# A change to a kernel

A Trainium2 kernel in Tile. Each change is traced through the code before it is run; then its result is given, and at the end why.

## The inputs

From the reference program:

~~~python
D_MODEL = 1024
BATCH = 1
SEQ = 256
DEPTH = 1
CHUNK = 64
Q_BLOCK = 128
HEAD_DIM = 64
D_MIX = D_MODEL
SB_HEADS = 8
SB_WIDTH = SB_HEADS * HEAD_DIM
RW_WIDTH = D_MIX - SB_WIDTH
RW_HEADS = RW_WIDTH // HEAD_DIM
DECAY_LORA = 64
AAA_LORA = 64
GATE_LORA = 128
RW_PROJ = 3 * RW_WIDTH + DECAY_LORA + AAA_LORA + GATE_LORA
PROJ_WIDTH = 3 * SB_WIDTH + RW_PROJ
D_FF = 2816
FFN_HALF = 0.5
RMS_EPS = 1e-6
LNX_EPS = 64e-5
GRID_W = 64
CTX_LEN = 256
A_HEADS = 8
A_KV_HEADS = 2
A_GROUPS = A_HEADS // A_KV_HEADS
B_HEADS = 8
B_KV_HEADS = 2
B_GROUPS = B_HEADS // B_KV_HEADS
WINDOW = 128
BLOCK = 128
ROPE_THETA = 10000.0
CONV_WIDTH = 3
LN_EPS = 1e-5
QK_EPS = 1e-6
N_MOD = 6
DEEPNORM_ALPHA = (2.0 * DEPTH) ** 0.25
DEEPNORM_BETA = (8.0 * DEPTH) ** -0.25
OFF_QA = 0
OFF_KA = OFF_QA + A_HEADS * HEAD_DIM
OFF_VA = OFF_KA + A_KV_HEADS * HEAD_DIM
OFF_QB = OFF_VA + A_KV_HEADS * HEAD_DIM
OFF_KB = OFF_QB + B_HEADS * HEAD_DIM
OFF_VB = OFF_KB + B_KV_HEADS * HEAD_DIM
def setup_inputs(seed=0):
    out = dict(first_inputs(seed))
    for name, value in second_inputs(seed + 1).items():
        if name != "x":
            out[name + "_2"] = value
    return out
def setup_inputs(seed=0):
    import zlib
    import numpy as np
    out = dict(_drawn_inputs(seed))
    spreads = {}
    factors = {'sb_q_norm': 4.313,
     'sb_k_norm': 4.529,
     'rw_w2': 6.397,
     'rw_a0': 4.218,
     'rw_k_k': 5.569,
     'rw_k_a': 3.489,
     'rw_ln_w': 4.018,
     'rw_ln_b': 8.0,
     'norm_ffn2': 3.541,
     'ctx_2': 8.0,
     'c_ctx_2': 5.106,
     'b_mod_2': 6.092,
     'b_in_2': 8.0,
     'attn_sink_2': 8.0,
     'q_norm_g_2': 8.0,
     'k_norm_g_2': 8.0,
     'w_branch_b_2': 3.617,
     'ln1_b_2': 2.872,
     'conv_b_2': 8.0,
     'ln2_b_2': 2.851}
    for name, (base, spread) in spreads.items():
        noise = np.random.default_rng([zlib.crc32(name.encode()), seed]).standard_normal(out[name].shape)
        drawn = base * np.exp(spread * noise) if base else spread * noise
        out[name] = jnp.asarray(drawn.astype(out[name].dtype))
    for name, factor in factors.items():
        out[name] = (out[name] * factor).astype(out[name].dtype)
    return out
~~~

## The kernel

This version passes the check below. Parts that the changes do not touch are left out, as marked.

~~~python
import math
from contextlib import ExitStack
import numpy as np
import concourse.bass as bass
import concourse.tile as tile
from concourse import mybir
F32 = mybir.dt.float32
F32R = mybir.dt.float32r
I32 = mybir.dt.int32
AF = mybir.ActivationFunctionType
ALU = mybir.AluOpType
AX = mybir.AxisListType
D = 1024
DFF = 2816
T = 256
RMS_EPS = 1e-6
# ... lines 17 to 20 left out
class Stream:
    def __init__(self, e, ahead=3, dma_ahead=6):
        self.e, self.ahead, self.dma_ahead = e, ahead, dma_ahead
        self.src, self.raw, self.parts = [], {}, {}
        self.nd = self.ns = 0
        self.pool = set()
    def add(self, ap, kt, cols, use=None):
        self.src.append((ap, kt, cols, use))
        return len(self.src) - 1
    def stage(self):
        self.pool |= set(range(len(self.src), len(self.src) + NPOOL))
    def load(self, i):
        e, nc = self.e, self.e.nc
        while self.nd < len(self.src) and self.nd <= i + self.dma_ahead:
            ap, kt, cols, _ = self.src[self.nd]
# ... lines 36 to 39 left out
    def prefetch(self, i):
        e, nc = self.e, self.e.nc
        self.load(i)
        while self.ns < len(self.src) and self.ns <= i + self.ahead:
            ap, kt, cols, use = self.src[self.ns]
            raw = self.raw.pop(self.ns)
            if use is not None:
# ... lines 47 to 62 left out
def kblock(w, k0, kt, c0, cols):
    return w[k0 * 128:(k0 + kt) * 128, c0:c0 + cols].rearrange("(k p) f -> p k f", p=128)
# ... lines 65 to 68 left out
def rsqrt(e, v, shape, tag, bufs=None):
    nc = e.nc
    if shape[1] == 1:
        vh = e.small.tile(shape, F32, tag=tag + "h", name="rs_h")
        nc.vector.tensor_scalar(vh, v, -0.5, None, op0=ALU.mult)
    s = e.small.tile(shape, I32, tag=tag + "i", name="rs_i", bufs=bufs)
    nc.vector.tensor_scalar(s, v.bitcast(I32), 1, None, op0=ALU.logical_shift_right)
    y = e.small.tile(shape, F32, tag=tag + "y", name="rs_y", bufs=bufs and 2)
    nc.vector.tensor_scalar(y.bitcast(I32), s, -1.0, float(0x5F3759DF), op0=ALU.mult, op1=ALU.add)
    for _ in range(3):
        t = e.small.tile(shape, F32, tag=tag + "t", name="rs_t", bufs=bufs)
        if shape[1] == 1:
            nc.vector.scalar_tensor_tensor(t, y, vh, y, op0=ALU.mult, op1=ALU.mult)
        else:
            nc.vector.tensor_tensor(t, y, y, op=ALU.mult)
            nc.vector.scalar_tensor_tensor(t, t, -0.5, v, op0=ALU.mult, op1=ALU.mult)
        y2 = e.small.tile(shape, F32, tag=tag + "y", name="rs_y", bufs=bufs and 2)
# ... lines 86 to 116 stand in the diff
FF_W = 256
def ff_blocks(e, wg, wu, wd, c_u=0, extra=lambda m: None):
    s = e.stream
    plan = []
    s.stage()
    n = DFF // FF_W
    for m in range(n):
        c = m * FF_W
        g = [s.add(kblock(wg, k, 4, c, FF_W), 4, FF_W) for k in (0, 4)]
        u = [s.add(kblock(wu, k, 4, c_u + c, FF_W), 4, FF_W) for k in (0, 4)]
        cd = {0: (), n - 1: (c - FF_W, c)}.get(m, (c - FF_W,))
        plan.append((g, u, [s.add(kblock(wd, o // 128 + j, 1, 0, D), 1, D) for o in cd for j in range(FF_W // 128)]))
        extra(m)
    return plan
def ffn(e, p, plan, xh, xl, prep, act, done, hook=lambda group: None):
# ... lines 132 to 134 left out
    hs = []
    for gi, (g, u, d) in enumerate(plan):
        hh = p.tile([128, nj, T], F32R, tag="hh", name="hh", bufs=3)
        hl = p.tile([128, nj, T], F32R, tag="hl", name="hl", bufs=3)
        if gi == 0:
            tok = token_first(e, lambda: p.tile([128, FF_W], F32, tag="tok", name="tok"), g, xh, xl, prep)
        ps = [e.psw.tile([128, 2, T], F32, tag="wk", name="ps_gu") for _ in range(nj)]
        for n, bl in enumerate((g, u)):
            if gi == 0 and n == 0:
                continue
            for kb in range(2):
                wh, wl = s.get(bl[kb])
                for k in range(4):
                    for j in range(nj):
                        js = slice(j * 128, (j + 1) * 128)
                        mm3(nc, ps[j][:, n, :], wh[:, k, js], wl[:, k, js],
                            xh[kb][:, k, :], xl[kb][:, k, :], kb + k == 0, kb == 1 and k == 3)
        if gi == 0:
            y = [[e.psa.tile([128, 512], F32, tag="acc", name="y") for _ in range(2)] for _ in range(2)]
# ... lines 154 to 158 left out
        hs += [(hh[:, j, :], hl[:, j, :]) for j in range(nj)]
        last = gi == len(plan) - 1
        if d:
# ... lines 162 to 167 left out
            for j, i, half in order:
                if db[j] is None:
                    db[j] = s.get(d[j])
                wh, wl = db[j]
                fs, ts = slice(half * 512, (half + 1) * 512), slice(i * 128, (i + 1) * 128)
                mm3x(nc, y[i][half], hs[j][0][:, ts], hs[j][1][:, ts], wh[:, 0, fs], wl[:, 0, fs],
# ... lines 174 to 176 left out
            hs = hs[nj:]
        hook(gi)
def token_first(e, tmp, g, xh, xl, prep):
    nc = e.nc
    tok, parts = [], []
    for i in range(2):
        prep(i)
        ps = e.psa.tile([128, FF_W], F32, tag="acc", name="ps_tok")
        ts = slice(i * 128, (i + 1) * 128)
        for kb in range(2):
            if i == 0:
                parts.append(e.stream.get(g[kb]))
            wh, wl = parts[kb]
            for k in range(4):
                mm3x(nc, ps, xh[kb][:, k, ts], xl[kb][:, k, ts], wh[:, k, :], wl[:, k, :],
# ... lines 192 to 196 left out
def mm3x(nc, out, xh, xl, wh, wl, start, stop):
    nc.tensor.matmul(out, xh, wh, start=start, stop=False)
    nc.tensor.matmul(out, xh, wl, start=False, stop=False)
    nc.tensor.matmul(out, xl, wh, start=False, stop=stop)
# ... lines 201 to 210 left out
def make_env(ctx, tc):
# ... lines 212 to 214 left out
    e.small = ctx.enter_context(tc.tile_pool(name="small", bufs=3))
    e.wraw = ctx.enter_context(tc.tile_pool(name="wraw", bufs=WR))
    e.wsp = ctx.enter_context(tc.tile_pool(name="wsp", bufs=WS))
    e.dram = ctx.enter_context(tc.tile_pool(name="dram", bufs=1, space=bass.MemoryType.DRAM))
    e.xp = ctx.enter_context(tc.tile_pool(name="xp", bufs=1))
    e.psa = ctx.enter_context(tc.tile_pool(name="psa", bufs=4, space=bass.MemoryType.PSUM))
    e.psw = ctx.enter_context(tc.tile_pool(name="psw", bufs=4, space=bass.MemoryType.PSUM))
    e.stream = Stream(e)
    return e
def bcast_row(e, pool, row, tag, n=D):
# ... lines 225 to 241 stand in the diff
NB = 21
WB = 2
WIDTH = 3
HS_ = 1
SIDE = 0.7
NPOOL = 4
SIDE2 = 0.9
NT2 = 5
WR = 4
# ... lines 251 to 260 left out
def mix_blocks(e, w_in, w_out):
    s = e.stream
    pl = {}
# ... lines 264 to 266 left out
    pl["wag"] = [s.add(kblock(w_in, k, 4, 3072, 256), 4, 256) for k in (0, 4)]
    pl["rk"] = cols(2048)
    pl["rr"] = cols(1536)
    pl["rv"] = cols(2560)
    pl["q"] = cols(0)
    pl["k"] = cols(512)
    pl["v"] = cols(1024)
    pl["out"] = [s.add(kblock(w_out, k, 1, 0, D), 1, D) for k in range(8)]
    return pl
def proj_tok(e, bl, ps, src):
    kt = 8 // len(bl)
    for b, blk in enumerate(bl):
        wh, wl = e.stream.get(blk)
        for out, (xh, xl, i) in zip(ps, src):
            ts = slice(i * 128, (i + 1) * 128)
            for k in range(b * kt, (b + 1) * kt):
                mm3x(e.nc, out, xh[k // 4][:, k % 4, ts], xl[k // 4][:, k % 4, ts], wh[:, k % kt, :], wl[:, k % kt, :],
                     k == 0, k == 7)
            yield 3 * kt
def proj_feat(e, bl, xh, xl, n, done):
    kt = 8 // len(bl)
    ps = [e.psw.tile([128, T], F32, tag="wk", name="ps_f") for _ in range(n)]
    for b, blk in enumerate(bl):
        wh, wl = e.stream.get(blk)
        for j in range(n):
            js = slice(j * 128, (j + 1) * 128)
            for k in range(b * kt, (b + 1) * kt):
                mm3(e.nc, ps[j], wh[:, k % kt, js], wl[:, k % kt, js], xh[k // 4][:, k % 4, :], xl[k // 4][:, k % 4, :],
# ... lines 295 to 298 left out
def vec_columns(e, a):
# ... lines 300 to 313 left out
    ps = e.psw.tile([128, 32], F32, tag="wk", name="ps_v")
# ... lines 315 to 322 left out
def mix_consts(e, p, a):
# ... lines 324 to 332 left out
    run(vec)
# ... lines 334 to 340 left out
def mix_stage(e, p, x, sts, a, pl, consts):
# ... lines 342 to 344 left out
    def A(name):
        return p.tile([128, 1024], F32, tag="A", name=name, bufs=NA)
    def B(name, n=4):
        return p.tile([128, n, 512 // n], F32, tag="B", name=name, bufs=NB)
    def big(ap, b):
        return ap.rearrange("p (b n) -> p b n", b=b)
    xh, xl = split_tiles(p, "xh", "A", NA), split_tiles(p, "xl", "A", NA)
    early = A("early")
    w2, a2, selT = early[0:65, 0:512], early[64:128, 512:1024], early[0:8, 512:1024]
    for t, src in ((w2[0:64, :], a["rw_w2"][0]), (w2[64:65, :], a["rw_w0"][0:1, :]), (a2, a["rw_a2"][0]), (selT, a["sel"])):
        nc.sync.dma_start(t, src)
# ... lines 356 to 362 stand in the diff
        with e.tc.high_priority(HS_):
            nc.scalar.activation(dst, ps, AF.Copy, scale=e.omu[:, vc:vc + 1])
            nc.vector.scalar_tensor_tensor(dst[:, 1:T], ps[:, 0:T - 1], e.vec[:, V_MU + vc:V_MU + vc + 1], dst[:, 1:T],
                                           op0=ALU.mult, op1=ALU.add)
    def rw_cols(key, n, vc, dst):
        run(proj_feat(e, pl[key], xh, xl, n, lambda j, ps: shifted(ps, vc + j, dst[:, j, :])))
    def sb_cols(key):
        pss = [e.psw.tile([128, 512], F32, tag="wk", name="ps_qk") for _ in range(2)]
        yield from proj_tok(e, pl[key], pss, [(xh, xl, 0), (xh, xl, 1)])
        v = e.small.tile([128, 16], F32, tag="v16", name="v16")
        for i, ps in enumerate(pss):
            t1 = B("t1", 1)[:, 0, :]
            nc.scalar.square(t1, ps)
            nc.vector.reduce_sum(v[:, 8 * i:8 * i + 8], t1.rearrange("p (h d) -> p h d", h=8), axis=AX.X)
        nc.vector.tensor_scalar(v, v, 1.0 / 64, RMS_EPS, op0=ALU.mult, op1=ALU.add)
        rs = rsqrt(e, v, [128, 16], "r16")
        qn = []
        for i, ps in enumerate(pss):
            qn.append(B("qn", 1)[:, 0, :])
            nc.vector.tensor_tensor(qn[i].rearrange("p (h d) -> p h d", h=8), ps.rearrange("p (h d) -> p h d", h=8),
                                    rs[:, 8 * i:8 * i + 8].unsqueeze(2).to_broadcast([128, 8, 64]), op=ALU.mult)
        return qn
    def sb_T(key, qn):
        dst = big(A(key + "T"), 4)
        for i in range(2):
            pt = e.psw.tile([128, 4, 128], F32, tag="wk", name="ps_qkT")
# ... lines 389 to 398 left out
    for j in range(2):
        pt = e.psw.tile([128, T], F32, tag="wk", name="ps_wag")
# ... lines 401 to 406 left out
    psn = e.psa.tile([128, 2, 8], F32, tag="acc", name="ps_n")
# ... lines 408 to 411 left out
    nv = e.small.tile([128, 16], F32, tag="v16", name="nv")
    nc.vector.tensor_scalar(nv, psn.rearrange("p i h -> p (i h)"), 1e-24, None, op0=ALU.max)
    rt = rsqrt(e, nv, [128, 16], "r16")
    rn = p.tile([8, T], F32, name="rn")
    psr = e.psa.tile([8, T], F32, tag="acc", name="ps_rn")
# ... lines 417 to 423 left out
    for i in range(2):
        ps = e.psa.tile([128, 512], F32, tag="acc", name="ps_z")
# ... lines 426 to 428 left out
    for m in range(2):
        ps = e.psa.tile([128, 2, T], F32, tag="acc", name="ps_a")
# ... lines 431 to 442 left out
    PP = [A("PP").rearrange("p (c i s t) -> p c i s t", c=2, i=2, s=2) for _ in range(2)]
    PI = big(A("PI"), 4)
    for c in range(4):
        ps = e.psa.tile([128, 2, 2, 128], F32, tag="acc", name="ps_cs")
# ... lines 447 to 454 left out
    for m in range(2):
        ps = e.psa.tile([128, 2, T], F32, tag="acc", name="ps_b")
# ... lines 457 to 479 left out
    psb = e.psa.tile([128, 2, 8], F32, tag="acc", name="ps_bonus")
# ... lines 481 to 484 left out
    def token_major(src, dst):
        for i in range(2):
            ps = e.psa.tile([128, 4, 128], F32, tag="acc", name="ps_tm")
            for c in range(4):
                nc.tensor.transpose(ps[:, c, :], src(c, i), e.ident)
# ... lines 490 to 493 left out
    XA = [[p.tile([128, 4, 128], F32, tag="B", name="XA", bufs=NB) for _ in range(2)] for _ in range(2)]
# ... lines 495 to 499 left out
                           ps[:, 2 * hg:2 * hg + 2, :].rearrange("p c (h n) -> p c h n", h=2))
    token_major(lambda c, i: PP[c // 2][:, c % 2, i, 1, :], to_xa)
    token_major(feat(bt), to(Bt))
    token_major(feat(kt), to(Kt))
    token_major(feat(xv), to(Vt))
    lnwb = big(A("lnwb"), 2)
    for n, v in enumerate(("rw_ln_w", "rw_ln_b")):
        nc.gpsimd.dma_start(lnwb[:, n, :], a[v][0].partition_broadcast(128))
    yl = big(A("yl"), 2)
# ... lines 509 to 530 stand in the diff
    def side():
        nonlocal osb
        qn = yield from sb_cols("q")
        kn = yield from sb_cols("k")
        qT = sb_T("q", qn)
        yield 4
        sv = big(A("sv"), 2)
        pss = [e.psw.tile([128, 512], F32, tag="wk", name="ps_v") for _ in range(2)]
        yield from proj_tok(e, pl["v"], pss, [(xh, xl, 0), (xh, xl, 1)])
        for i, ps in enumerate(pss):
            nc.scalar.copy(sv[:, i, :], ps)
        kT = sb_T("k", kn)
        yield 4
        osb = big(A("osb"), 2)
        for g in (0, 2):
            yield from stick_pair(e, A, B, g, qT, kT, sv, gain, osb)
        out_tiles()
        out_T(0, 0, 4)
        yield HOLD
# ... lines 550 to 563 stand in the diff
        pass
def alternate(*steps):
    steps = list(steps)
    while steps:
        for t in list(steps):
            n = next(t, None)
            if n is None:
                steps.remove(t)
            else:
                yield n
HOLD = -1
def interleave(main, side, ratio, late=None):
    owed, held, free = 0.0, False, False
    for n in main:
# ... lines 578 to 583 left out
        while owed > 0:
            m = next(side, None)
            if m is None:
# ... lines 587 to 593 left out
def rwkv_stage(e, p, B, A, big, PP, PC, bt, kt, Bt, Kt, Vt, XA, bonus, wag, g2, lnwb, yl):
    nc, c_ = e.nc, e.cst
    HS = [slice(0, 64), slice(64, 128)]
    def bc(m, n, w=128):
        return m.unsqueeze(1).to_broadcast([128, n, w])
    Rh = big(A("Rh"), 4)
    def states(hg, HB, GT):
        M = None
        for n in range(1, 4):
            pc = PC[:, 2 * hg:2 * hg + 2, (n - 1) // 2, (n - 1) % 2:(n - 1) % 2 + 1].to_broadcast([128, 2, 64])
            if n == 1:
                M = HB[0]
            else:
                ps = e.psa.tile([128, 2, 64], F32, tag="acc", name="ps_M")
# ... lines 608 to 617 left out
            cs = slice(n * 64, (n + 1) * 64)
            yq = yl[:, i, :].rearrange("p (c q d) -> p c q d", q=2, d=64)
            for par in range(2):
                ps = e.psa.tile([128, 2, 64], F32, tag="acc", name="ps_y2")
# ... lines 622 to 627 left out
        hs = slice(hg * 256, (hg + 1) * 256)
        def h4(t):
            return t.rearrange("p i (h d) -> p i h d", d=64)
        def s4(t):
            return t.unsqueeze(3).to_broadcast([128, 2, 4, 64])
        yv = yl[:, :, hs]
        pg = e.psa.tile([128, 2, 256], F32, tag="acc", name="ps_g2")
        for i in range(2):
            nc.tensor.matmul(pg[:, i, :], wag[:, 1, i * 128:(i + 1) * 128], g2[:, hs], start=True, stop=True)
        bv = B("bv", 2)
        for i in range(2):
            nc.gpsimd.tensor_tensor(bv[:, i, :].rearrange("p (h d) -> p h d", h=4),
# ... lines 640 to 645 stand in the diff
        nc.vector.tensor_scalar(mean, mean, 1.0 / 64, None, op0=ALU.mult)
        nc.vector.tensor_tensor(h4(yv), h4(yv), s4(mean), op=ALU.subtract)
        yield 4
        s2 = B("s2", 2)
        nc.scalar.square(s2, yv)
        v = e.small.tile([128, 2, 4], F32, tag="vy", name="vy")
# ... lines 652 to 663 stand in the diff
        first = [rwkv_unit(e, p, B, bc, HS, hg, i, PP[hg], PC, bt, kt, Bt, Kt, Vt, XA[i][hg], yl, Rh, HB, GT)
                 for i in range(2)]
        tasks += [(first[0], ()), (first[1], ()), (states(hg, HB, GT), first)]
        last = tasks[-1][0]
    active, ended = [], []
    while tasks or active:
        while tasks and len(active) < WIDTH and all(t in ended for t in tasks[0][1]):
            active.append(tasks.pop(0)[0])
            if active[-1] is last:
                yield HOLD
        for t in list(active):
            n = next(t, None)
            if n is None:
# ... lines 677 to 680 left out
def rwkv_unit(e, p, B, bc, HS, hg, i, PPh, PC, bt, kt, Bt, Kt, Vt, XA, yl, Rh, HB, GT):
    nc, c_ = e.nc, e.cst
    RB, U, AB = (B(n) for n in ("RB", "U", "AB"))
    ts = slice(i * 128, (i + 1) * 128)
# ... lines 685 to 687 left out
    for par in range(2):
        ps = e.psa.tile([128, 2, 2, 128], F32, tag="acc", name="ps_m1")
        for j in range(2):
            nc.tensor.matmul(ps[:, j], bt[HS[par], c0 + j, ts], PPh[HS[par], j, i], start=True, stop=True)
# ... lines 692 to 694 left out
    for par in range(2):
        ps = e.psa.tile([128, 2, 128], F32, tag="acc", name="ps_m3")
        for j in range(2):
            nc.tensor.matmul(ps[:, j, :], PPh[HS[par], j, i, 1, :], bt[HS[par], c0 + j, ts], start=True, stop=True)
# ... lines 699 to 701 left out
    Tm, RK, AK = (B(n) for n in ("Tm", "RK", "AK"))
    nc.gpsimd.tensor_tensor(Tm, AB, bc(c_["m1"], 4), op=ALU.mult)
    nc.gpsimd.tensor_tensor(Tm, Tm, bc(e.ident, 4), op=ALU.add)
    for par in range(2):
        ps = e.psa.tile([128, 2, 2, 128], F32, tag="acc", name="ps_m2")
        for j in range(2):
            nc.tensor.matmul(ps[:, j], kt[HS[par], c0 + j, ts], PPh[HS[par], j, i], start=True, stop=True)
# ... lines 709 to 713 left out
    yv = yl[:, i, hg * 256:(hg + 1) * 256].rearrange("p (h n) -> p h n", h=4)
    for dst, src in ((XA[:, :, 0:64], AK), (yv, RK)):
        ps = e.psa.tile([128, 4, 64], F32, tag="acc", name="ps_x")
        for u in range(4):
            nc.tensor.matmul(ps[:, u, :], src[:, u, :], head(Vt, u), start=True, stop=True)
        nc.scalar.copy(dst, ps)
        yield 4
    for s in (2, 4, 8, 16, 32):
        nb = 64 // s
        def part(t, o):
            return t.rearrange("p h (b o s) -> p h b o s", o=2, s=s)[:, :, :, o, :]
        Q = B("Q")
        ps = e.psa.tile([128, 4, 128], F32, tag="acc", name="ps_q")
# ... lines 727 to 730 left out
        pu = e.psa.tile([128, 4, nb, s], F32, tag="acc", name="ps_u")
        for u in range(4):
            nc.tensor.matmul(pu[:, u], Tm[:, u, :], part(Q, 1)[:, u], start=True, stop=True)
        nc.vector.tensor_tensor(part(U, 1), part(U, 1), pu, op=ALU.add)
        if s < 32:
            pt = e.psa.tile([128, 4, nb, s], F32, tag="acc", name="ps_t")
            for u in range(4):
                nc.tensor.matmul(pt[:, u], Q[:, u, :], part(Tm, 0)[:, u], start=True, stop=True)
            nc.vector.tensor_tensor(part(Tm, 0), part(Tm, 0), pt, op=ALU.add)
        yield 8
    ST = B("ST")
    ps = e.psa.tile([128, 4, 128], F32, tag="acc", name="ps_st")
# ... lines 743 to 746 left out
    ps = e.psa.tile([128, 4, 64], F32, tag="acc", name="ps_y")
    for u in range(4):
        nc.tensor.matmul(ps[:, u, :], RB[:, u, :], ST[:, u, 0:64], start=True, stop=True)
    nc.vector.tensor_tensor(yv, yv, ps, op=ALU.add)
    ps = e.psa.tile([128, 2, 128], F32, tag="acc", name="ps_r")
    for u in range(4):
        nc.tensor.matmul(ps[HS[u % 2], u // 2, :], ST[:, u, 64:128], RB[:, u, :], start=True, stop=True)
    nc.vector.tensor_tensor(Rh[:, c0:c0 + 2, ts], ps, PPh[:, :, i, 0, :], op=ALU.add)
    yield 8
    for half in range(2):
# ... lines 757 to 760 left out
        ps = e.psa.tile([128, 2, 64], F32, tag="acc", name="ps_h")
# ... lines 762 to 766 left out
        nc.vector.tensor_tensor(HB[n], ps, PC[:, c0:c0 + 2, i, half:half + 1].to_broadcast([128, 2, 64]), op=ALU.mult)
        if n > 0:
            ps = e.psa.tile([128, 2, 64], F32, tag="acc", name="ps_g")
# ... lines 770 to 774 left out
def stick_pair(e, A, B, g0, qT, kT, sv, gain, osb):
    nc, c_ = e.nc, e.cst
    HS = [slice(0, 64), slice(64, 128)]
    gs = (g0, g0 + 1)
    def bc2(m):
        return m.unsqueeze(1).to_broadcast([128, 2, 128])
    L, W = ({g: A(n)[:, 0:768].rearrange("p (b j t) -> p b j t", b=3, j=2) for g in gs} for n in "LW")
    for g in gs:
        for j in range(2):
            hp = HS[j]
            ps = e.psw.tile([128, 3, 128], F32, tag="wk", name="ps_z")
# ... lines 786 to 800 left out
    for g in gs:
        ps = e.psw.tile([128, 2, 2, 128], F32, tag="wk", name="ps_c")
# ... lines 803 to 806 left out
        ps = e.psw.tile([128, 2, 128], F32, tag="wk", name="ps_c2")
# ... lines 808 to 816 left out
    for g in gs:
        ps = e.psw.tile([128, 2, 2, 64], F32, tag="wk", name="ps_o")
        for j in range(2):
            hs = slice((2 * g + j) * 64, (2 * g + j + 1) * 64)
            nc.tensor.matmul(ps[:, 0, j, :], W[g][:, 0, j, :], sv[:, 0, hs], start=True, stop=True)
            nc.tensor.matmul(ps[:, 1, j, :], W[g][:, 1, j, :], sv[:, 0, hs], start=True, stop=False)
            nc.tensor.matmul(ps[:, 1, j, :], W[g][:, 2, j, :], sv[:, 1, hs], start=False, stop=True)
        pss.append(ps.rearrange("p i j d -> p (i j) d"))
        yield 6
    v = e.small.tile([128, 8], F32, tag="v8", name="v8")
    s2 = B("so", 8)
    for n, pv in enumerate(pss):
        sl = slice(4 * n, 4 * n + 4)
        nc.scalar.square(s2[:, sl], pv)
    nc.vector.reduce_sum(v, s2, axis=AX.X)
    nc.vector.tensor_scalar(v, v, 1.0 / 64, RMS_EPS, op0=ALU.mult, op1=ALU.add)
    r = rsqrt(e, v, [128, 8], "r8")
    for n, (g, pv) in enumerate(zip(gs, pss)):
        sl = slice(4 * n, 4 * n + 4)
        nc.vector.tensor_tensor(s2[:, sl], pv, r[:, sl].unsqueeze(2).to_broadcast([128, 4, 64]), op=ALU.mult)
        nc.gpsimd.tensor_tensor(osb[:, :, g * 128:(g + 1) * 128], s2[:, sl].rearrange("p (i j) d -> p i (j d)", i=2),
                                gain[:, g * 128:(g + 1) * 128].unsqueeze(1).to_broadcast([128, 2, 128]), op=ALU.mult)
    yield PAUSE
ALPHA = 2.0 ** 0.25
class Mod:
    def __init__(self, e, a):
        self.e, self.a = e, a
        self.acc, self.ready = {}, []
        self.rows = e.dram.tile([2, 6, D], F32, name="mod")
    def extra(self, vectors, groups):
        todo = [(r, k) for r in vectors for k in range(8)]
        def go(m):
            if m in groups:
                n, o = len(groups), groups.index(m)
                for r, k in todo[o * len(todo) // n:(o + 1) * len(todo) // n]:
                    self.e.stream.add(kblock(self.a["w_mod_2"][0], k, 1, r * D, D), 1, D,
                                      lambda raw, r=r, k=k: self.step(r, k, raw))
        return go
    def begin(self):
# ... lines 856 to 862 left out
        ps = e.psw.tile([128, 16], F32, tag="wk", name="ps_c")
# ... lines 864 to 866 left out
    def step(self, r, k, raw):
        nc = self.e.nc
        for v in range(2 if r < 2 else 1):
            c = self.c[:, 8 * v + k:8 * v + k + 1]
            if k == 0:
                self.acc[r, v] = self.pool.tile([128, D], F32, tag="macc", name="macc", bufs=4)
                nc.vector.tensor_scalar(self.acc[r, v], raw[:, 0, :], c, None, op0=ALU.mult)
            else:
                nc.vector.scalar_tensor_tensor(self.acc[r, v], raw[:, 0, :], c, self.acc[r, v], op0=ALU.mult, op1=ALU.add)
        if k == 7:
            self.ready.append([r, 2])
    def finish(self, now=False):
# ... lines 879 to 881 left out
        while self.ready and (now or self.ready[0][1] <= 0):
# ... lines 883 to 886 left out
            bias = self.a["b_mod_2"][0:1, r * D:(r + 1) * D]
            for q in range(2 * nv):
                nc.gpsimd.dma_start(bm[32 * q:32 * q + 1, :], bias[:, (q % 2) * 512:(q % 2 + 1) * 512])
            ps = e.psw.tile([128, 512], F32, tag="wk", name="ps_mod")
# ... lines 891 to 907 left out
    ps = e.psw.tile([128, n], F32, tag="wk", name="ps_col")
# ... lines 909 to 912 left out
def affine_T(e, tmp, src, half, i, sc, sh, dst_h, dst_l):
    nc = e.nc
    ps = e.psw.tile([128, 4, 128], F32, tag="wk", name="ps_aT")
# ... lines 916 to 924 left out
    sl = slice(i * 128, (i + 1) * 128)
# ... lines 926 to 947 left out
    for name, src, n in (("sink", "attn_sink_2", 8), ("qg", "q_norm_g_2", 64), ("kg", "k_norm_g_2", 64)):
# ... lines 949 to 964 left out
        for half in range(2):
# ... lines 966 to 971 left out
def attn_stage(e, p, x, a, pl, c_):
    nc = e.nc
    sink = c_["sink"]
    def A(name):
        return p.tile([128, 1024], F32, tag="A", name=name, bufs=NA2)
# ... lines 977 to 985 left out
    def kv_products(src):
        out = []
        for n in range(2):
            ps = e.psa.tile([128, 2, 256], F32, tag="acc", name="ps_kv")
            for i in range(2):
                ts = slice(i * 128, (i + 1) * 128)
                for b, (wh, wl) in enumerate(kvb[n]):
                    for k in range(4):
                        mm3x(nc, ps[:, i, :], src[0][b][:, k, ts], src[1][b][:, k, ts], wh[:, k, :], wl[:, k, :],
# ... lines 995 to 999 left out
    def head_norm(t, n, g):
        sq = twide("sq")[:, 0:n * 64]
        nc.scalar.square(sq, t)
        v = e.small.tile([128, n], F32, tag=f"v{n}", name="v")
        nc.vector.reduce_sum(v, heads(sq), axis=AX.X)
        nc.vector.tensor_scalar(v, v, 1.0 / 64, 1e-6, op0=ALU.mult, op1=ALU.add)
        r = rsqrt(e, v, [128, n], f"r{n}")
        nc.vector.tensor_tensor(heads(t), heads(t), r.unsqueeze(2).to_broadcast([128, n, 64]), op=ALU.mult)
        nc.gpsimd.tensor_tensor(heads(t), heads(t), g.unsqueeze(1).to_broadcast([128, n, 64]), op=ALU.mult)
    def rope2(t, n, i, dst):
# ... lines 1010 to 1014 left out
        for o in range(2):
            nc.gpsimd.tensor_tensor(s5[:, :, :, o, :], t5[:, :, :, 1 - o, :],
                                    sn[:, :, o, :].unsqueeze(1).to_broadcast([128, n, 2, 16]), op=ALU.mult)
        nc.vector.tensor_tensor(heads(t), heads(t), cos.unsqueeze(1).to_broadcast([128, n, 64]), op=ALU.mult)
        nc.vector.tensor_tensor(dst, twice(t, n), twice(sw, n), op=ALU.add)
    def twice(t, n):
        return heads(t).unsqueeze(2).to_broadcast([128, n, 2, 64])
# ... lines 1022 to 1024 left out
    def keys(pss, st0):
        k2 = []
        for n, ps in enumerate(pss):
            bias = c_["bkv"][:, n, :]
            k = twide("k")[:, 0:256]
            nc.vector.tensor_tensor(k.rearrange("p (i c) -> p i c", i=2), ps[:, :, 0:128],
                                    bias[:, 0:128].unsqueeze(1).to_broadcast([128, 2, 128]), op=ALU.add)
            nc.vector.tensor_tensor(V[n][:, st0:st0 + 2, :, 0:64],
                                    ps[:, :, 128:256].rearrange("p i (h d) -> p i h d", h=2),
                                    heads(bias[:, 128:256]).unsqueeze(1).to_broadcast([128, 2, 2, 64]), op=ALU.add)
# ... lines 1035 to 1037 left out
            if st0 == 0:
# ... lines 1039 to 1044 left out
    def keys_T(k2, st0):
        for n in range(2):
            pt = e.psw.tile([128, 2, 2, 128], F32, tag="wk", name="ps_kT")
# ... lines 1048 to 1050 left out
            ks = slice(st0 * 128, (st0 + 2) * 128)
# ... lines 1052 to 1055 left out
    def query_products(n):
        pss = [e.psw.tile([128, 512], F32, tag="wk", name="ps_q2") for _ in range(2)]
        run(proj_tok(e, pl["q"][n], pss, [(*hx, 0), (*hx, 1)]))
# ... lines 1059 to 1061 left out
        for i, ps in enumerate(pss):
# ... lines 1063 to 1070 left out
    def queries_T(n, q2):
        qT[n] = [p.tile([128, 8, 128], F32R, tag="A", name=f"qT{n}", bufs=NA2) for _ in range(2)]
        for i in range(2):
            for h2 in range(2):
                pt = e.psw.tile([128, 4, 128], F32, tag="wk", name="ps_qT")
# ... lines 1076 to 1084 left out
        for half in range(2):
# ... lines 1086 to 1094 left out
    run(queries_T(0, q0))
    gates = []
    def gate(n):
# ... lines 1098 to 1103 left out
        yield from proj_feat(e, pl["gate"][n], *hx, 2, act)
    o = [view(A(f"o{n}"), 2) for n in range(2)]
    def scores(n, i, hs, nm, P):
        kv = hs // 4
        ps = e.psa.tile([128, 512], F32, tag="acc", name="ps_s")
        q = qT[n][i][:, hs, :]
        nc.tensor.matmul(ps, q, kh[n][:, kv, :], start=True, stop=False)
        nc.tensor.matmul(ps, q[0:64], kl[n][:, kv, :], start=False, stop=True)
        if n == 0:
            ms = slice((1 - i) * 128, (2 - i) * 128)
            nc.vector.tensor_tensor(ps[:, ms], ps[:, ms], c_["win"][:, i * 128:(i + 1) * 128], op=ALU.add)
        m = e.small.tile([128, 1], F32, tag="m1", name="m1")
        nc.vector.reduce_max(m, ps, axis=AX.X)
        c = nm[:, hs % 4:hs % 4 + 1]
        if n == 0:
            nc.vector.tensor_scalar(c, m, -0.125, c_["nsink"][:, hs:hs + 1], op0=ALU.mult, op1=ALU.min)
        else:
            nc.vector.tensor_scalar(c, m, -0.125, None, op0=ALU.mult)
        nc.scalar.activation(P, ps, AF.Exp, scale=0.125, bias=c)
    def values(n, hs, P, po):
        pt = e.psa.tile([128, 4, 128], F32, tag="acc", name="ps_pT")
        for st in range(4):
            nc.tensor.transpose(pt[:, st, :], P[:, st * 128:(st + 1) * 128], e.ident)
        PT = p.tile([128, 4, 128], F32, tag="PT", name="PT", bufs=2)
        if hs % 2:
# ... lines 1129 to 1132 left out
        for st in range(4):
            nc.tensor.matmul(po, PT[:, st, :], V[n][:, st, hs // 4, :], start=st == 0, stop=st == 3)
    def attention(n):
        for i in range(2):
            prev = None
            for hs in range(9):
                if hs < 8:
                    if hs % 4 == 0:
                        nm = e.small.tile([128, 4], F32, tag="nm", name="nm")
                    P = p.tile([128, 512], F32, tag="P", name="P", bufs=3)
                    scores(n, i, hs, nm, P)
                    yield 2
                if prev is not None:
                    ph, pP, pnm = prev
                    if ph % 4 == 0:
                        po = e.psw.tile([128, 4, 65], F32, tag="wk", name="ps_pv")
                    yield from values(n, ph, pP, po[:, ph % 4, :])
                    yield 4
                    if ph % 4 == 3:
                        den = e.small.tile([128, 4], F32, tag="den", name="den")
                        if n == 0:
                            es = e.small.tile([128, 4], F32, tag="es", name="es")
# ... lines 1155 to 1159 left out
                        rd = e.small.tile([128, 4], F32, tag="rd", name="rd")
                        nc.vector.reciprocal(rd, den)
                        nc.vector.tensor_tensor(o[n][:, i, (ph - 3) * 64:(ph + 1) * 64].rearrange("p (h d) -> p h d", d=64),
                                                po[:, :, 0:64], rd.unsqueeze(2).to_broadcast([128, 4, 64]), op=ALU.mult)
                if hs < 8:
                    prev = (hs, P, nm)
    def side():
        q = queries(1, q1)
        yield 6
        for n in range(2):
            yield from gate(n)
        yield from queries_T(1, q)
        for n in range(2, 8):
            yield from gate(n)
    side = side()
    oT = []
    for n in range(2):
# ... lines 1177 to 1179 left out
        th, tl = ([p.tile([128, 4, T], F32R, tag="A", name=f"oT{n}{q}", bufs=NA2)] for q in "hl")
        for i in range(2):
            split_T(e, o[n][:, i, :], 0, i, th, tl)
        oT.append((th[0], tl[0]))
    run(side)
    mh, ml = split_tiles(p, "mh", "A", NA2), split_tiles(p, "ml", "A", NA2)
    for n in range(4):
        bl = [e.stream.get(b) for b in pl["branch"][n]]
        for j in range(2):
            f = 2 * n + j
            js = slice(j * 128, (j + 1) * 128)
            ps = e.psw.tile([128, 2, T], F32, tag="wk", name="ps_br")
# ... lines 1192 to 1205 left out
    sts = stats(e, x)
    y = [[e.psa.tile([128, 512], F32, tag="acc", name="y2") for _ in range(2)] for _ in range(2)]
    bl = {}
    for k, i, half in ([(k, i, half) for k in range(4) for i in range(2) for half in range(2)]
                       + [(k, i, half) for i in range(2) for half in range(2) for k in range(4, 8)]):
        if k not in bl:
            bl[k] = e.stream.get(pl["out"][k])
        wh, wl = bl[k]
        ts, fs = slice(i * 128, (i + 1) * 128), slice(half * 512, (half + 1) * 512)
# ... lines 1215 to 1220 stand in the diff
    nc.vector.tensor_tensor(t, ps, g[:, fs], op=ALU.mult)
    nc.vector.scalar_tensor_tensor(x[:, fs], x[:, fs], ALPHA, t, op0=ALU.mult, op1=ALU.add)
    nc.vector.bn_stats(st[:, half, :], x[:, fs])
def ln_finish(e, x, st):
    nc = e.nc
    mv = e.small.tile([128, 2], F32, tag="mv", name="mv")
    nc.vector.bn_aggr(mv, st)
    v = e.small.tile([128, 1], F32, tag="v1", name="v1")
    nc.vector.tensor_scalar(v, mv[:, 1:2], 1e-5, None, op0=ALU.add)
    r = rsqrt(e, v, [128, 1], "r1")
    for h in range(2):
        fs = slice(h * 512, (h + 1) * 512)
        nc.vector.tensor_scalar(x[:, fs], x[:, fs], mv[:, 0:1], r, op0=ALU.subtract, op1=ALU.mult)
# ... lines 1234 to 1250 left out
def conv_consts(e, p, a):
    nc = e.nc
    cwv = a["conv_w_2"][0]
    cw0 = yield from columns(e, p, "cw0", [cwv[0], cwv[1]])
    cw1 = yield from columns(e, p, "cw1", [cwv[2], a["conv_b_2"][0]])
    c2 = yield from columns(e, p, "c2", [e.mod.rows[0, 3], e.mod.rows[0, 4], a["ln1_g_2"][0], a["ln1_b_2"][0]])
    sc = p.tile([128, 8], F32, name="sc2")
    sh = p.tile([128, 8], F32, name="sh2")
    nc.vector.tensor_scalar(c2[:, 8:16], c2[:, 8:16], 1.0, None, op0=ALU.add)
    nc.vector.tensor_tensor(sc, c2[:, 8:16], c2[:, 16:24], op=ALU.mult)
    nc.vector.tensor_tensor(sh, c2[:, 8:16], c2[:, 24:32], op=ALU.mult)
    nc.vector.tensor_tensor(sh, sh, c2[:, 0:8], op=ALU.add)
    return sc, sh, [cw0, cw1]
def conv_stage(e, p, x, a, plan, sts, out, consts):
    nc = e.nc
    sc, sh, cw = consts
    e.stream.load(plan[0][0][0])
# ... lines 1268 to 1274 stand in the diff
    e.mod.pool = p
    rows = {}
    for name, src in (("ln1_g", a["ln1_g_2"][0]), ("ln1_b", a["ln1_b_2"][0]), ("ln2_g", a["ln2_g_2"][0]),
                      ("ln2_b", a["ln2_b_2"][0])):
        rows[name] = p.tile([128, D], F32, name=name, bufs=1)
        nc.sync.dma_start(rows[name], src.partition_broadcast(128))
    sts = stats(e, x)
    def hook(group):
        e.mod.finish()
        if group == 8:
            rows["g2"] = p.tile([128, D], F32, name="g2", bufs=1)
# ... lines 1286 to 1290 left out
    def done(i, half, y):
        fs = slice(half * 512, (half + 1) * 512)
        residual(e, p.tile([128, 512], F32, tag="gy", name="gy"), x[i], y, rows["g2"], fs, sts[i], half)
        if half == 1:
            ln_finish(e, x[i], sts[i])
            for h in range(2):
                hs = slice(h * 512, (h + 1) * 512)
                nc.vector.tensor_tensor(x[i][:, hs], x[i][:, hs], rows["ln2_g"][:, hs], op=ALU.mult)
                nc.vector.tensor_tensor(x[i][:, hs], x[i][:, hs], rows["ln2_b"][:, hs], op=ALU.add)
                nc.sync.dma_start(out[0, i * 128:(i + 1) * 128, hs], x[i][:, hs])
    ffn(e, p, plan, xh, xl, prep, conv_act(e, p, cw), done, hook)
# ... lines 1302 to 1350 left out
_OUT = (1, T, D)
STAGES = ("ffn1", "mix", "ffn2", "second")
def selectors():
    return (np.arange(512)[None, :] // 64 == np.arange(8)[:, None]).astype(np.float32)
def load_consts(e, pool, name, src, where):
    t = pool.tile([128, src.shape[1]], F32, name=name)
    e.nc.sync.dma_start(t, src)
    return {k: t[:, o:o + w] for k, (o, w) in where.items()}
def build(tc, a, out, stages=STAGES):
    nc = tc.nc
    with ExitStack() as ctx:
        e = make_env(ctx, tc)
        x = []
        for i in range(2):
            t = e.xp.tile([128, D], F32, tag=f"x{i}", name=f"x{i}")
# ... lines 1366 to 1369 left out
        pl = {}
        e.mod = Mod(e, a) if "second" in stages else None
        for s in stages:
            if s == "mix":
                pl[s] = mix_blocks(e, a["w_in"][0], a["w_out"][0])
            elif s == "second":
                pl[s] = attn_blocks(e, a["w_in_2"][0], a["w_branch_a_2"][0], a["w_branch_b_2"][0], a["w_out_2"][0])
                pl["conv"] = ff_blocks(e, a["w_up_2"][0], a["w_up_2"][0], a["w_down_2"][0], DFF,
                                       e.mod.extra(MOD_V[2], MOD_G[2]))
            else:
                part = int(s == "ffn2")
                pl[s] = ff_blocks(e, a[s + "_gate"][0], a[s + "_up"][0], a[s + "_down"][0],
                                  extra=e.mod.extra(MOD_V[part], MOD_G[part]) if e.mod else lambda m: None)
        sts = stats(e, x)
        for i in range(2):
            for h in range(2):
# ... lines 1386 to 1391 stand in the diff
            def step(self):
                try:
                    next(self.gen)
                except StopIteration as r:
                    self.result, self.open = r.value, False
            def hook(self, group):
                if self.open and group >= self.at:
                    self.step()
            def __call__(self):
                while self.open:
                    self.step()
                return self.result
        def ffn_stage(name, *steps):
            def hook(group):
                for t in steps:
                    t.hook(group)
                if mod:
                    mod.finish(group == DFF // FF_W - 1)
# ... lines 1410 to 1416 stand in the diff
            sts = ffn_stage("ffn1", *([Steps(mod.begin(), 0)] if mod else []), consts,
                            Steps((load_gain(e, a["norm_mix"][0]) for _ in range(1)), 2))
            with tc.tile_pool(name="mix", bufs=1) as p:
                sts = mix_stage(e, p, x, sts, a, pl["mix"], consts())
        with tc.tile_pool(name="convc", bufs=1) as pv:
            conv = Steps(conv_consts(e, pv, a), CONV_AT)
            with tc.tile_pool(name="ctx", bufs=1) as pc:
                ctx_ = Steps(ctx_stage(e, pc, a), 1)
                sts = ffn_stage("ffn2", *([ctx_, conv] if mod else []))
                if mod:
                    with tc.tile_pool(name="attn", bufs=1) as p:
                        sts = attn_stage(e, p, x, a, pl["second"], ctx_())
            if mod:
                with tc.tile_pool(name="conv", bufs=2) as p:
                    conv_stage(e, p, x, a, pl["conv"], sts, out, conv())
# ... lines 1432 to 1434 left out
def kernel(**inputs):
    import concourse.bacc as bacc
    from concourse.bass_utils import run_bass_kernel_spmd
# ... lines 1438 to 1452 left out
~~~

## The check

Each version is built for the chip and then run in the instruction-level simulator with its race detector on. The run must end, and the outputs must be finite and agree with the reference within bounds. A version can fail by a data race, a semaphore race, a deadlock, NaN or inf, wrong values, a read of memory that it has not written, or a refusal by the build. The simulator fills memory that was never written with NaN and refuses most reads of bytes that still belong to an earlier tile. Tile gives a tile its slot at its first write; tiles of one tag take their slots in the order in which the code first writes them, while other ready work may be reordered; a deadlock over slots is found when the kernel is built.

## Change 1, to the kernel above

~~~diff
--- before.py
+++ after.py
@@ -86,31 +86,39 @@
         nc.vector.scalar_tensor_tensor(y2, t, 1.5, y, op0=ALU.add, op1=ALU.mult)
         y = y2
     return y
-def split_T(e, src, half, i, dst_h, dst_l, k0=0):
+def split_T(e, src, half, i, dst_h, dst_l, k0=0, ps=None):
     nc = e.nc
     n = src.shape[1] // 128
-    ps = e.psw.tile([128, n, 128], F32, tag="wk", name="ps_T")
+    if ps is None:
+        ps = e.psw.tile([128, n, 128], F32, tag="wk", name="ps_T")
     for j in range(n):
         nc.tensor.transpose(ps[:, j, :], src[:, j * 128:(j + 1) * 128], e.ident)
     dh, dl = (d[half][:, k0:k0 + n, i * 128:(i + 1) * 128] for d in (dst_h, dst_l))
     nc.scalar.copy(dh, ps)
     nc.vector.tensor_tensor(dl, ps, dh.bitcast(F32), op=ALU.subtract)
 def stats(e, x):
-    return [e.small.tile([128, 2, 6], F32, tag="st", name="st") for _ in x]
-def rms_norm_T(e, x, sts, g, xn, dst_h, dst_l, tiles=(0, 1)):
-    nc = e.nc
-    for i in tiles:
-        mv = e.small.tile([128, 2], F32, tag="mv", name="mv")
-        nc.vector.bn_aggr(mv, sts[i])
-        v = e.small.tile([128, 1], F32, tag="v1", name="v1")
-        nc.vector.scalar_tensor_tensor(v, mv[:, 0:1], mv[:, 0:1], mv[:, 1:2], op0=ALU.mult, op1=ALU.add)
-        nc.vector.tensor_scalar(v, v, RMS_EPS, None, op0=ALU.add)
-        r = rsqrt(e, v, [128, 1], "r1")
-        t = xn()
-        for h in range(2):
-            sl = slice(h * 512, (h + 1) * 512)
-            nc.vector.scalar_tensor_tensor(t[:, sl], x[i][:, sl], r, g[:, sl], op0=ALU.mult, op1=ALU.mult)
-            split_T(e, t[:, sl], h, i, dst_h, dst_l)
+    return [e.small.tile([128, 2, 6], F32, tag="st", name="st", bufs=4) for _ in x]
+def rms_vec(e, x, st, g, t):
+    nc = e.nc
+    mv = e.small.tile([128, 2], F32, tag="mv", name="mv")
+    nc.vector.bn_aggr(mv, st)
+    v = e.small.tile([128, 1], F32, tag="v1", name="v1")
+    nc.vector.scalar_tensor_tensor(v, mv[:, 0:1], mv[:, 0:1], mv[:, 1:2], op0=ALU.mult, op1=ALU.add)
+    nc.vector.tensor_scalar(v, v, RMS_EPS, None, op0=ALU.add)
+    r = rsqrt(e, v, [128, 1], "r1")
+    for h in range(2):
+        sl = slice(h * 512, (h + 1) * 512)
+        nc.vector.scalar_tensor_tensor(t[:, sl], x[:, sl], r, g[:, sl], op0=ALU.mult, op1=ALU.mult)
+def rms_norm_T(e, x, sts, i, xn, dst_h, dst_l):
+    t = e.xn0 if i == 0 else xn()
+    if i == 1:
+        rms_vec(e, x[i], sts[i], e.g, t)
+    for h in range(2):
+        split_T(e, t[:, h * 512:(h + 1) * 512], h, i, dst_h, dst_l)
+def early_norm(e, x, sts, i):
+    if i == 0:
+        e.xn0 = e.xp.tile([128, D], F32, tag="xn0", name="xn0")
+        rms_vec(e, x[0], sts[0], e.g, e.xn0)
 def load_gain(e, row):
     e.g = e.xp.tile([128, D], F32, tag="gB", name="gB")
     e.nc.sync.dma_start(e.g, row.partition_broadcast(128))
@@ -225,17 +233,19 @@
     t = pool.tile([128, n], F32, tag=tag, name=tag)
     e.nc.scalar.dma_start(t, row.partition_broadcast(128))
     return t
-def swiglu_stage(e, p, x, sts, plan, hook):
+def swiglu_stage(e, p, x, sts, plan, hook, early):
     nc = e.nc
     xh, xl = split_tiles(p, "xh", bufs=1), split_tiles(p, "xl", bufs=1)
     e.stream.load(plan[0][0][0])
     st0, sts = sts, stats(e, x)
     def prep(i):
-        rms_norm_T(e, x, st0, e.g, lambda: p.tile([128, D], F32, tag="xn", name="xn"), xh, xl, (i,))
+        rms_norm_T(e, x, st0, i, lambda: p.tile([128, D], F32, tag="xn", name="xn"), xh, xl)
     def done(i, half, y):
         fs = slice(half * 512, (half + 1) * 512)
         nc.vector.scalar_tensor_tensor(x[i][:, fs], y, 0.5, x[i][:, fs], op0=ALU.mult, op1=ALU.add)
         nc.vector.bn_stats(sts[i][:, half, :], x[i][:, fs])
+        if early and half == 1:
+            early_norm(e, x, sts, i)
     ffn(e, p, plan, xh, xl, prep, swiglu_act(e, p), done, hook)
     return sts
 NA = 18
@@ -356,7 +366,7 @@
     e.stream.load(pl["wag"][0])
     st0, sts = sts, stats(e, x)
     def prep(i):
-        rms_norm_T(e, x, st0, e.g, lambda: A("xn"), xh, xl, (i,))
+        rms_norm_T(e, x, st0, i, lambda: A("xn"), xh, xl)
     tok = token_first(e, lambda: B("tok", 2)[:, 0, :], pl["wag"], xh, xl, prep)
     load_gain(e, a["norm_ffn2"][0])
     def shifted(ps, vc, dst):
@@ -509,22 +519,27 @@
     oh, ol = [], []
     def out_T(part, k0, k1):
         for i in range(2):
-            split_T(e, (osb, yl)[part][:, i, k0 * 128:k1 * 128], 0, i, oh[part:], ol[part:], k0)
+            split_T(e, (osb, yl)[part][:, i, k0 * 128:k1 * 128], 0, i, oh[part:], ol[part:], k0,
+                    e.psa.tile([128, k1 - k0, 128], F32, tag="acc", name="ps_oT"))
+    pso = []
     def out(part, k0, k1):
+        if not pso:
+            pso.extend([e.psw.tile([128, 512], F32, tag="wk", name="ps_o") for _ in range(2)] for _ in range(2))
         bl = [e.stream.get(b) for b in pl["out"][4 * part + k0:4 * part + k1]]
         for i in range(2):
             ts = slice(i * 128, (i + 1) * 128)
             for half in range(2):
-                ps = e.psw.tile([128, 512], F32, tag="wk", name="ps_o")
                 fs = slice(half * 512, (half + 1) * 512)
                 for k in range(k0, k1):
                     wh, wl = bl[k - k0]
-                    mm3x(nc, ps, oh[part][:, k, ts], ol[part][:, k, ts], wh[:, 0, fs], wl[:, 0, fs],
-                         k == k0, k == k1 - 1)
+                    mm3x(nc, pso[i][half], oh[part][:, k, ts], ol[part][:, k, ts], wh[:, 0, fs], wl[:, 0, fs],
+                         part + k == 0, part == 1 and k == 3)
                     yield 3
-                nc.vector.tensor_tensor(x[i][:, fs], x[i][:, fs], ps, op=ALU.add)
-                if part == 1:
+                if part == 1 and k1 == 4:
+                    nc.vector.tensor_tensor(x[i][:, fs], x[i][:, fs], pso[i][half], op=ALU.add)
                     nc.vector.bn_stats(sts[i][:, half, :], x[i][:, fs])
+            if part == 1 and k1 == 4:
+                early_norm(e, x, sts, i)
     def out_tiles():
         for l, n in ((oh, "oh"), (ol, "ol")):
             l.append(p.tile([128, 4, T], F32R, tag="A", name=n, bufs=NA))
@@ -550,14 +565,16 @@
         yield 6
         for k0 in (0, 2):
             yield from out(0, k0, k0 + 2)
+        out_tiles()
+        out_T(1, 0, 2)
+        yield 2
+        yield from out(1, 0, 2)
     osb = None
     side = side()
     interleave(rwkv_stage(e, p, B, A, big, PP, PC, bt, kt, Bt, Kt, Vt, XA, bonus, wag, g2, lnwb, yl), side, SIDE, LATE)
     run(side)
-    out_tiles()
-    for k0 in (0, 2):
-        out_T(1, k0, k0 + 2)
-    run(out(1, 0, 4))
+    out_T(1, 2, 4)
+    run(out(1, 2, 4))
     return sts
 def run(steps):
     for _ in steps:
@@ -640,6 +657,9 @@
                                     Vt[:, i, hs].rearrange("p (h d) -> p h d", h=4),
                                     bonus[:, i, 4 * hg:4 * hg + 4].unsqueeze(2).to_broadcast([128, 4, 64]), op=ALU.mult)
         nc.gpsimd.tensor_tensor(bv, bv, lnwb[:, 1, hs].unsqueeze(1).to_broadcast([128, 2, 256]), op=ALU.add)
+        gw = B("gw", 2)
+        nc.vector.tensor_tensor(gw, pg, lnwb[:, 0, hs].unsqueeze(1).to_broadcast([128, 2, 256]), op=ALU.mult)
+        nc.vector.tensor_tensor(bv, pg, bv, op=ALU.mult)
         yield 4
         mean = e.small.tile([128, 2, 4], F32, tag="mean", name="mean")
         nc.vector.reduce_sum(mean, h4(yv), axis=AX.X)
@@ -652,12 +672,11 @@
         nc.vector.reduce_sum(v, h4(s2), axis=AX.X)
         vf = v.rearrange("p i h -> p (i h)")
         nc.vector.tensor_scalar(vf, vf, 1.0 / 64, 64e-5, op0=ALU.mult, op1=ALU.add)
+        nc.gpsimd.tensor_tensor(yv, yv, gw, op=ALU.mult)
         r = rsqrt(e, vf, [128, 8], "r8")
         yield 4
         nc.vector.tensor_tensor(h4(yv), h4(yv), s4(r.rearrange("p (i h) -> p i h", i=2)), op=ALU.mult)
-        nc.vector.tensor_tensor(yv, yv, lnwb[:, 0, hs].unsqueeze(1).to_broadcast([128, 2, 256]), op=ALU.mult)
         nc.vector.tensor_tensor(yv, yv, bv, op=ALU.add)
-        nc.vector.tensor_tensor(yv, yv, pg, op=ALU.mult)
     tasks = []
     for hg in range(2):
         HB, GT = {}, {}
@@ -1215,6 +1234,8 @@
         mm3x(nc, y[i][half], mh[k // 4][:, k % 4, ts], ml[k // 4][:, k % 4, ts], wh[:, 0, fs], wl[:, 0, fs], k == 0, k == 7)
         if k == 7:
             residual(e, t512("gy"), x[i], y[i][half], g1, fs, sts[i], half)
+        if k == 7 and i == 0 and half == 1:
+            ln_finish(e, x[0], sts[0])
     return sts
 def residual(e, t, x, ps, g, fs, st, half):
     nc = e.nc
@@ -1268,7 +1289,8 @@
     xh, xl = split_tiles(p, "xh", bufs=1), split_tiles(p, "xl", bufs=1)
     st0 = sts
     def prep(i):
-        ln_finish(e, x[i], st0[i])
+        if i == 1:
+            ln_finish(e, x[i], st0[i])
         for half in range(2):
             affine_T(e, lambda: p.tile([128, 4, 128], F32, tag="hT", name="hT"), x[i][:, half * 512:(half + 1) * 512],
                      half, i, sc, sh, xh, xl)
@@ -1386,6 +1408,7 @@
                 nc.vector.bn_stats(sts[i][:, h, :], x[i][:, h * 512:(h + 1) * 512])
         if stages[0] != "second":
             load_gain(e, a["norm_" + stages[0]][0])
+            early_norm(e, x, sts, 0)
         class Steps:
             def __init__(self, gen, at):
                 self.gen, self.at, self.result, self.open = gen, at, None, True
@@ -1410,7 +1433,7 @@
             with tc.tile_pool(name=name, bufs=2) as p:
                 if mod:
                     mod.pool = p
-                return swiglu_stage(e, p, x, sts, pl[name], hook)
+                return swiglu_stage(e, p, x, sts, pl[name], hook, name == "ffn1")
         mod = e.mod
         with tc.tile_pool(name="mixc", bufs=1) as pm:
             consts = Steps(mix_consts(e, pm, a), 2)
~~~

### Trace

1. Hunks in order.
- `split_T`: optional `ps`, otherwise a `wk` tile as before.
- `stats`: tag `st` goes to 4 slots.
- `rms_norm_T` is split: `rms_vec` does the vector part, and `early_norm` writes a new `xp` tile `xn0` for i == 0. `prep(0)` only transposes `e.xn0`.
- `swiglu_stage`: `early` flag, with `early_norm` in `done`.
- `mix_stage`: `prep` takes `i`; `out_T` uses an `acc` tile; `out` accumulates in four `wk` tiles `pso`.
- `side`: `out_tiles`, `out_T(1, 0, 2)` and `out(1, 0, 2)` move into it.
- `states` tail: new B tile `gw`; the order of the products changes.
- `attn_stage`/`conv_stage`: `ln_finish` of x[0] moves to the end of attention.
- `build`: `early_norm` at the start, and the flag `name == "ffn1"`.

2. `split_T` and `out_T`. For `out_T(1, 0, 2)` the source is `yl[:, i, 0:256]`, so n = 2 and the PSUM tile is [128, 2, 128], 1 KiB, one bank. The destination is `oh[1:][0][:, 0:2, ...]`, which needs `oh` of length 2. `out_tiles()` has run twice by then, once before `out_T(0, 0, 4)` and once just before this call. The last call, `out_T(1, 2, 4)`, writes `[:, 2:4]`, so columns 0 to 3 of `oh[1]` and `ol[1]` are all written before the products that read them. This closes.

3. `pso` accumulation. The flags are `part + k == 0` and `part == 1 and k == 3`.
- `out(0,0,2)`: k = 0 starts each of the four tiles; k = 1 continues.
- `out(0,2,4)`: k = 2, 3 give part + k = 2, 3, no start.
- `out(1,0,2)`: part + k = 1, 2, no start.
- `out(1,2,4)`: k = 3 stops.

Each tile is [128, 512] fp32, exactly one bank. The Trainium skill's PSUM page states that a start clears the bits of the whole bank on the quadrants written, so another group's start could hurt only inside that bank. No other tile lives there while `pso` is live. The groups stay intact, and the sum is added to x once, when `k1 == 4`, in place of two additions.

4. Is there a `wk` deadlock, since `pso` takes all four slots until the end of mix? After `out(0, ...)` first writes them, the side emits `out_T(1, 0, 2)` and `out(1, ...)`; the first now uses `acc`. The printed PSUM tiles of `rwkv_stage` and `rwkv_unit` (`ps_M`, `ps_y2`, `pg`, `ps_m1` to `ps_g`) are all from `psa`. The stick products and projections come before `pso` in the side. `Mod.step` uses no PSUM, so prefetching the next stage cannot ask for `wk`. `early_norm` asks for none either. The next `wk` writer is in ffn2, after the final read of `pso`. No cycle is visible.

5. The `acc` slots now serve `out_T` too. Its tile is filled by transposes and drained by one copy and one subtraction with no yield inside. `pg` formerly lived to the end of `states`; its last read is now `nc.vector.tensor_tensor(bv, pg, bv, op=ALU.mult)`, before the next `yield 4`. The tail therefore holds no `acc` tile across its yields, so pressure falls there.

6. Does `out_T(1, 0, 2)` come before yl of head group 0 is final? The side stops at `yield HOLD`, and the main generator yields HOLD when `states(1)` becomes active. That needs both hg = 1 units in `ended`. The WIDTH of 3 with head-of-line order activates `states(0)` no later than those units, in the same round. A unit has two `ps_x` yields, five doubling yields and more; `states` has three iterations plus the tail. Some yields in both are left out, as is the body of `interleave`. The side must also emit both `out(0, ...)` calls first, with `yield 3` after each of 16 matmul triples. Nothing printed shows `states(0)` still running by then. Columns 256 to 511 are transposed only after `run(side)`, when the main generator has been exhausted.

7. A slots. At that point the live large tiles are about bt, kt, two PP, Bt, Kt, Vt, lnwb, yl, Rh, osb, oh and ol: 13, plus two new ones, against `NA = 18`. qT, kT, sv, L and W have had their last reads emitted earlier in the side. This closes as far as printed names go.

8. B slots with `gw`. In the `states(0)` tail: bv, gw and s2 are three; two hg = 1 units hold at most about RB, U, AB, Tm, RK, AK and one more, 14; XA of hg 1 is two. That is 19, plus the side's `so`: 20 of `NB = 21`. RK and AK die after `ps_x`, before Q, so the real figure is lower. Some B users are left out, but the tail's tiles end without needing anything from the units. No cycle is shown.

9. Algebra of the tail. Old: ((yv·r)·w + bv)·pg. New: yv·(pg·w)·r + bv·pg, equal up to rounding. The in-place `nc.gpsimd.tensor_tensor(yv, yv, gw, ...)` is emitted after `nc.scalar.square(s2, yv)`, so the variance reads the centred value; Tile orders the write after that read. The GpSimd operands are yv and gw, both SBUF. The skill bars GpSimd from PSUM, and pg is read only by `nc.vector`, with one PSUM input each time. Shapes are [128, 2, 256] throughout.

10. `xn0` and `e.g`. At build, `load_gain` precedes `early_norm`. In ffn1 the step at group 2 loads `norm_mix`; `done` runs in the last group, 10, so `e.g` is the mix gain there. Mix `prep(1)` uses that gain, then `load_gain(e, a["norm_ffn2"][0])` follows `token_first`, and the `early_norm` at the end of `out(1, 2, 4)` uses it for ffn2. `xn0` has one slot: its transposes in each `prep(0)` come long before the next write. x[0] does not change between `early_norm` and the next `prep(0)`.

11. Are both halves of the statistics present? In mix both halves precede `early_norm(e, x, sts, i)`. In ffn1 the call sits at `half == 1`; the order line is left out, but conv's `done` makes the same demand with `ln_finish` at `half == 1`. Two old and two new `st` tiles fit four slots.

12. `ln_finish` in attention: the second list runs i, half, k from 4 to 7, so at i = 0, half = 1, k = 7 both `residual` calls are emitted. `conv_stage` skips i = 0, so x[0] is normalised once. No read of x[0] between is printed.

13. Space: `xn0` adds 4096 bytes per partition and `st` 64 bytes. The total cannot be formed because WS, NA2 and the constants are left out. This stays a modest risk.

14. Weighing. No printed line gives a fault. The riskiest new access is the transposing read of `yl[:, i, 0:256]` inside the side; the HOLD gate at `if active[-1] is last` and the preceding `out(0, ...)` work close it in practice. Remaining risk is the unseen SBUF total, then slots of B. A pass is the forecast.

Verdict before the run: it passes the check (chance of passing: 82 in 100).

### Result

The version passed the check.

## Why change 1 passed

A near version read memory that it had not written, or went out of bounds:

~~~text
RuntimeError: Attempt to read data for sbuf tensor st_9068 (id: 1359) accessed memory that's potentially conflicting with
  - st_2306 (line 100, 
~~~

From that version to this one:

~~~diff
--- before.py
+++ after.py
@@ -1235,5 +1235,5 @@
         if k == 7:
             residual(e, t512("gy"), x[i], y[i][half], g1, fs, sts[i], half)
-        if i == 0 and half == 1:
+        if k == 7 and i == 0 and half == 1:
             ln_finish(e, x[0], sts[0])
     return sts
~~~

The easiest place to break is the early `ln_finish(e, x[0], sts[0])` in the attention output loop. `sts = stats(e, x)` only names the `st` tiles; they are filled by `nc.vector.bn_stats(st[:, half, :], x[:, fs])` inside `residual`, which is emitted under `if k == 7:`.

The first list of the loop runs k from 0 to 3 across i and half, so i = 0, half = 1 comes up at k = 0, before any `residual`. The second list runs i, then half, then k from 4 to 7. With `if k == 7 and i == 0 and half == 1:` the call comes once, right after the second `residual` for x[0], when both halves of its statistics are written. In `conv_stage`, `if i == 1:` keeps x[0] from being normalised a second time before the convolution.

The near version lacks only `k == 7`. Its condition holds at eight trips, first at k = 0. The message reports a read of `st_9068` on bytes that conflict with an older tile, `st_2306`; it does not print the instruction, but the reader is likely `nc.vector.bn_aggr(mv, st)`. The deciding rule, that most reads of bytes that still belong to an earlier tile are refused, comes from the check's description and the message; the trip order comes from the code.

The trace in hindsight. The forecast was right. Step 12 decided it: it walked the second list and placed the call at k = 7, after both `residual` calls for i = 0, which is the point the near version breaks. The last step ranked the read of `yl` as riskiest instead, but no run shows a fault there.

One figure in step 3 is false: before the change each half row of x took three additions, one each from `out(0, 0, 2)`, `out(0, 2, 4)` and `out(1, 0, 4)`, not two. The forecast did not rest on it.

Steps 6, 8 and 11 rested partly on left-out lines, and steps 7 and 13 on totals that could not be fully formed. For this build the pass settles the slot and space doubts, and within the check's bounds the order doubts. It does not settle anything about a chip: not run.

To carry over. When a finishing step is moved up into a loop that accumulates over k, walk every list the loop runs through and check that its guard includes the k at which the statistics it reads are written.
